# Loop order of the split-precision projection matmuls on the tensor engine: token blocks taken in pairs inside `group`

A Trainium2 kernel in raw Bass, reviewed for correctness before it was run.

## The reference

~~~python
import math
import jax, jax.numpy as jnp
from jax import lax
import numpy as np
D_MODEL = 1024
BATCH = 1
SEQ = 512
DEPTH = 2
DIFF_HEADS = 4
DIFF_QK_DIM = 32
DIFF_V_DIM = 64
MLA_HEADS = 6
MLA_Q_RANK = 256
MLA_KV_RANK = 128
MLA_NOPE_DIM = 64
MLA_ROPE_DIM = 32
MLA_V_DIM = 64
DIL_HEADS = 6
DIL_HEAD_DIM = 64
DIL_PAIRS = ((128, 1), (512, 4), (2048, 16))
BAND_BLOCK = 64
Q_BLOCK = 128
ROPE_THETA = 10000.0
A_QK_WIDTH = DIFF_HEADS * 2 * DIFF_QK_DIM
A_WIDTH = DIFF_HEADS * DIFF_V_DIM
B_WIDTH = MLA_HEADS * MLA_V_DIM
C_WIDTH = DIL_HEADS * DIL_HEAD_DIM
MIX_WIDTH = A_WIDTH + B_WIDTH + C_WIDTH
IN_WIDTH = 2 * A_QK_WIDTH + A_WIDTH + MLA_Q_RANK + MLA_KV_RANK + MLA_ROPE_DIM + 3 * C_WIDTH
PEER_HEADS = 8
PEER_N_KEYS = 128
PEER_N_EXPERTS = PEER_N_KEYS * PEER_N_KEYS
PEER_QUERY_DIM = 256
PEER_HALF_DIM = PEER_QUERY_DIM // 2
PEER_TOPK = 16
PEER_CHUNK = 128
DEEPNORM_ALPHA = (2 * DEPTH) ** 0.25
DEEPNORM_BETA = (8 * DEPTH) ** -0.25
LN_EPS = 1e-5
NEG_INF = -1e30
kernel_name = 'hybrid_diff_mla_dilated_peer_encoder'
def rms_norm(x, g):
    x32 = x.astype(jnp.float32)
    y = x32 * lax.rsqrt(jnp.mean(x32 * x32, axis=-1, keepdims=True) + LN_EPS)
    return (y * g.astype(jnp.float32)).astype(x.dtype)
def layer_norm(x, g, b):
    x32 = x.astype(jnp.float32)
    xc = x32 - jnp.mean(x32, axis=-1, keepdims=True)
    var = jnp.mean(xc * xc, axis=-1, keepdims=True)
    y = xc * lax.rsqrt(var + LN_EPS) * g.astype(jnp.float32) + b.astype(jnp.float32)
    return y.astype(x.dtype)
def rope(t, pos):
    half = t.shape[-1] // 2
    inv_freq = jnp.exp(-math.log(ROPE_THETA) * jnp.arange(half, dtype=jnp.float32) / half)
    ang = pos.astype(jnp.float32)[:, None] * inv_freq[None, :]
    cos, sin = jnp.cos(ang), jnp.sin(ang)
    t32 = t.astype(jnp.float32)
    t1, t2 = t32[..., :half], t32[..., half:]
    return jnp.concatenate([t1 * cos - t2 * sin, t2 * cos + t1 * sin], axis=-1).astype(t.dtype)
def to_heads(t, n_heads):
    b, s, _ = t.shape
    return t.reshape(b, s, n_heads, -1).transpose(0, 2, 1, 3)
def from_heads(t):
    b, h, s, d = t.shape
    return t.transpose(0, 2, 1, 3).reshape(b, s, h * d)
def dense_attention(q, k, v, scale):
    b, h, s, dk = q.shape
    nb = s // Q_BLOCK
    qb = q.reshape(b, h, nb, Q_BLOCK, dk).transpose(2, 0, 1, 3, 4)
    def block(qi):
        sc = jnp.einsum('bhqd,bhkd->bhqk', qi, k, preferred_element_type=jnp.float32) * scale
        p = jax.nn.softmax(sc, axis=-1)
        return jnp.einsum('bhqk,bhkd->bhqd', p.astype(v.dtype), v)
    o = lax.map(block, qb)
    return o.transpose(1, 2, 0, 3, 4).reshape(b, h, s, v.shape[-1])
def banded_attention(q, k, v, half, scale):
    lead = q.shape[:-2]
    length, dk = q.shape[-2], q.shape[-1]
    dv = v.shape[-1]
    nb = -(-length // BAND_BLOCK)
    lp = nb * BAND_BLOCK
    span = BAND_BLOCK + 2 * half
    pad_q = [(0, 0)] * (q.ndim - 2) + [(0, lp - length), (0, 0)]
    pad_kv = [(0, 0)] * (q.ndim - 2) + [(half, half + lp - length), (0, 0)]
    qb = jnp.pad(q, pad_q).reshape(*lead, nb, BAND_BLOCK, dk)
    starts = jnp.arange(nb) * BAND_BLOCK
    idx = starts[:, None] + jnp.arange(span)[None, :]
    kb = jnp.take(jnp.pad(k, pad_kv), idx, axis=-2)
    vb = jnp.take(jnp.pad(v, pad_kv), idx, axis=-2)
    sc = jnp.einsum('...nqd,...nkd->...nqk', qb, kb, preferred_element_type=jnp.float32) * scale
    t = jnp.arange(BAND_BLOCK)[:, None]
    j = jnp.arange(span)[None, :]
    in_band = jnp.abs(j - half - t) <= half
    key_pos = starts[:, None, None] + j[None] - half
    mask = in_band[None] & (key_pos >= 0) & (key_pos < length)
    sc = jnp.where(mask, sc, NEG_INF)
    lse = jax.nn.logsumexp(sc, axis=-1)
    p = jnp.exp(sc - lse[..., None])
    o = jnp.einsum('...nqk,...nkd->...nqd', p.astype(v.dtype), vb)
    o = o.reshape(*lead, lp, dv)[..., :length, :]
    lse = lse.reshape(*lead, lp)[..., :length]
    return o, lse
def to_strided(t, dil):
    b, h, s, d = t.shape
    return t.reshape(b, h, s // dil, dil, d).swapaxes(2, 3)
def diff_attention(q, k, v, lam, subln_g, lambda_init, pos):
    b, s, _ = q.shape
    q = rope(to_heads(q, 2 * DIFF_HEADS), pos).reshape(b, DIFF_HEADS, 2, s, DIFF_QK_DIM)
    k = rope(to_heads(k, 2 * DIFF_HEADS), pos).reshape(b, DIFF_HEADS, 2, s, DIFF_QK_DIM)
    v = to_heads(v, DIFF_HEADS)
    scale = DIFF_QK_DIM ** -0.5
    o1 = dense_attention(q[:, :, 0], k[:, :, 0], v, scale)
    o2 = dense_attention(q[:, :, 1], k[:, :, 1], v, scale)
    lam32 = lam.astype(jnp.float32)
    lam_full = (jnp.exp(jnp.sum(lam32[0] * lam32[1])) - jnp.exp(jnp.sum(lam32[2] * lam32[3]))
                + lambda_init)
    o = o1 - lam_full.astype(o1.dtype) * o2
    o = rms_norm(o, subln_g) * (1.0 - lambda_init)
    return from_heads(o)
def mla_attention(c_q, c_kv, k_rope, q_norm_g, kv_norm_g, w_uq, w_ukv, pos):
    b, s, _ = c_q.shape
    q = to_heads(rms_norm(c_q, q_norm_g) @ w_uq, MLA_HEADS)
    q = jnp.concatenate([q[..., :MLA_NOPE_DIM], rope(q[..., MLA_NOPE_DIM:], pos)], axis=-1)
    kv = to_heads(rms_norm(c_kv, kv_norm_g) @ w_ukv, MLA_HEADS)
    k_nope, v = kv[..., :MLA_NOPE_DIM], kv[..., MLA_NOPE_DIM:]
    k_pe = rope(k_rope[:, None], pos)
    k = jnp.concatenate([k_nope, jnp.broadcast_to(k_pe, (b, MLA_HEADS, s, MLA_ROPE_DIM))], axis=-1)
    o = dense_attention(q, k, v, (MLA_NOPE_DIM + MLA_ROPE_DIM) ** -0.5)
    return from_heads(o)
def dilated_attention(q, k, v, pos):
    b, s, _ = q.shape
    q = rope(to_heads(q, DIL_HEADS), pos)
    k = rope(to_heads(k, DIL_HEADS), pos)
    v = to_heads(v, DIL_HEADS)
    scale = DIL_HEAD_DIM ** -0.5
    outs, lses = [], []
    for window, dil in DIL_PAIRS:
        half = window // (2 * dil)
        o, lse = banded_attention(to_strided(q, dil), to_strided(k, dil), to_strided(v, dil), half, scale)
        outs.append(o.swapaxes(2, 3).reshape(b, DIL_HEADS, s, DIL_HEAD_DIM))
        lses.append(lse.swapaxes(2, 3).reshape(b, DIL_HEADS, s))
    wts = jax.nn.softmax(jnp.stack(lses), axis=0)
    o = jnp.einsum('pbhs,pbhsd->bhsd', wts.astype(v.dtype), jnp.stack(outs))
    return from_heads(o)
def peer_ffn(x, w_q, sub_keys, u, v):
    b, s, d = x.shape
    xt = x.reshape(-1, PEER_CHUNK, d)
    kk = PEER_TOPK
    def chunk(xc):
        c = xc.shape[0]
        q = (xc @ w_q).reshape(c, PEER_HEADS, 2, PEER_HALF_DIM)
        sc = jnp.einsum('chpd,hpnd->chpn', q, sub_keys, preferred_element_type=jnp.float32)
        top_s, top_i = lax.top_k(sc, kk)
        cand = top_s[:, :, 0, :, None] + top_s[:, :, 1, None, :]
        cand_s, cand_i = lax.top_k(cand.reshape(c, PEER_HEADS, kk * kk), kk)
        i1 = jnp.take_along_axis(top_i[:, :, 0], cand_i // kk, axis=-1)
        i2 = jnp.take_along_axis(top_i[:, :, 1], cand_i % kk, axis=-1)
        experts = i1 * PEER_N_KEYS + i2
        gates = jax.nn.softmax(cand_s, axis=-1)
        ue = jnp.take(u, experts, axis=0)
        ve = jnp.take(v, experts, axis=0)
        act = jax.nn.gelu(jnp.einsum('chkd,cd->chk', ue, xc), approximate=False)
        return jnp.einsum('chk,chkd->cd', gates.astype(xc.dtype) * act, ve)
    return lax.map(chunk, xt).reshape(b, s, d)
def setup_inputs(seed: int = 0) -> dict:
    key = jax.random.key(seed)
    ks = jax.random.split(key, 17)
    def nrm(k, shape, scale):
        return jax.random.normal(k, shape, jnp.float32) * scale
    L = DEPTH
    return {
        'x': nrm(ks[0], (BATCH, SEQ, D_MODEL), 1.0),
        'w_in': nrm(ks[1], (L, D_MODEL, IN_WIDTH), D_MODEL ** -0.5),
        'diff_lambda': nrm(ks[2], (L, 4, DIFF_QK_DIM), 0.1),
        'diff_subln_g': 1.0 + nrm(ks[3], (L, DIFF_V_DIM), 0.02),
        'mla_q_norm_g': 1.0 + nrm(ks[4], (L, MLA_Q_RANK), 0.02),
        'mla_kv_norm_g': 1.0 + nrm(ks[5], (L, MLA_KV_RANK), 0.02),
        'mla_w_uq': nrm(ks[6], (L, MLA_Q_RANK, MLA_HEADS * (MLA_NOPE_DIM + MLA_ROPE_DIM)), MLA_Q_RANK ** -0.5),
        'mla_w_ukv': nrm(ks[7], (L, MLA_KV_RANK, MLA_HEADS * (MLA_NOPE_DIM + MLA_V_DIM)), MLA_KV_RANK ** -0.5),
        'w_o': nrm(ks[8], (L, MIX_WIDTH, D_MODEL), MIX_WIDTH ** -0.5 * DEEPNORM_BETA),
        'ln1_g': 1.0 + nrm(ks[9], (L, D_MODEL), 0.02),
        'ln1_b': nrm(ks[10], (L, D_MODEL), 0.02),
        'peer_w_q': nrm(ks[11], (L, D_MODEL, PEER_HEADS * PEER_QUERY_DIM), D_MODEL ** -0.5),
        'peer_sub_keys': nrm(ks[12], (L, PEER_HEADS, 2, PEER_N_KEYS, PEER_HALF_DIM), PEER_HALF_DIM ** -0.5),
        'peer_u': nrm(ks[13], (L, PEER_N_EXPERTS, D_MODEL), D_MODEL ** -0.5),
        'peer_v': nrm(ks[14], (L, PEER_N_EXPERTS, D_MODEL), DEEPNORM_BETA),
        'ln2_g': 1.0 + nrm(ks[15], (L, D_MODEL), 0.02),
        'ln2_b': nrm(ks[16], (L, D_MODEL), 0.02),
    }
def reference(x, w_in, diff_lambda, diff_subln_g, mla_q_norm_g, mla_kv_norm_g, mla_w_uq, mla_w_ukv,
              w_o, ln1_g, ln1_b, peer_w_q, peer_sub_keys, peer_u, peer_v, ln2_g, ln2_b):
    pos = jnp.arange(x.shape[1], dtype=jnp.int32)
    sizes = (A_QK_WIDTH, A_QK_WIDTH, A_WIDTH, MLA_Q_RANK, MLA_KV_RANK, MLA_ROPE_DIM,
             C_WIDTH, C_WIDTH, C_WIDTH)
    cuts = np.cumsum(sizes)[:-1].tolist()
    for l in range(DEPTH):
        lambda_init = 0.8 - 0.6 * math.exp(-0.3 * (l + 1))
        h = x @ w_in[l]
        a_q, a_k, a_v, b_cq, b_ckv, b_kr, c_q, c_k, c_v = jnp.split(h, cuts, axis=-1)
        out_a = diff_attention(a_q, a_k, a_v, diff_lambda[l], diff_subln_g[l], lambda_init, pos)
        out_b = mla_attention(b_cq, b_ckv, b_kr, mla_q_norm_g[l], mla_kv_norm_g[l],
                              mla_w_uq[l], mla_w_ukv[l], pos)
        out_c = dilated_attention(c_q, c_k, c_v, pos)
        mix = jnp.concatenate([out_a, out_b, out_c], axis=-1) @ w_o[l]
        x = layer_norm(DEEPNORM_ALPHA * x + mix, ln1_g[l], ln1_b[l])
        ffn = peer_ffn(x, peer_w_q[l], peer_sub_keys[l], peer_u[l], peer_v[l])
        x = layer_norm(DEEPNORM_ALPHA * x + ffn, ln2_g[l], ln2_b[l])
    return x
_drawn_inputs = setup_inputs
def setup_inputs(seed=0):
    import zlib
    import numpy as np
    out = dict(_drawn_inputs(seed))
    spreads = {}
    factors = {'diff_subln_g': 2.941, 'mla_q_norm_g': 5.79, 'mla_kv_norm_g': 5.149}
    for name, (base, spread) in spreads.items():
        noise = np.random.default_rng([zlib.crc32(name.encode()), seed]).standard_normal(out[name].shape)
        drawn = base * np.exp(spread * noise) if base else spread * noise
        out[name] = __import__('jax').numpy.asarray(drawn.astype(out[name].dtype))
    for name, factor in factors.items():
        out[name] = (out[name] * factor).astype(out[name].dtype)
    return out
~~~

## The kernel before

This version passed the check below.

Parts that the change does not touch are left out, as marked.

~~~python
import math
from contextlib import ExitStack
import numpy as np
import concourse.bass as bass
from concourse import mybir
F32 = mybir.dt.float32
F32R = mybir.dt.float32r
U32 = mybir.dt.uint32
BF16 = mybir.dt.bfloat16
ALU = mybir.AluOpType
ACT = mybir.ActivationFunctionType
AX_X = mybir.AxisListType.X
ds = bass.ds
P = 128
L = 2
T = 512
D = 1024
TB = T // P
DC = D // P
AH, ADK, ADV = 4, 32, 64
BH, BNOPE, BROPE, BV = 6, 64, 32, 64
QR, KVR = 256, 128
CH, CDK = 6, 64
A_W, C_W = AH * ADV, CH * CDK
COL_AQ, COL_AK, COL_AV = 0, 256, 512
COL_CQ = 768
COL_CKV = COL_CQ + QR
COL_KR = COL_CKV + KVR
COL_C = COL_KR + BROPE
IN_W = COL_C + 3 * C_W
UQ_W = BH * (BNOPE + BROPE)
UKV_W = BH * (BNOPE + BV)
PH, NK, TOPK = 8, 128, 16
NEXP = NK * NK
ALPHA = (2 * L) ** 0.25
LN_EPS = 1e-5
IN_G, IN_N = 8, IN_W // 8
O_G, O_N = 4, D // 4
W_PER = IN_G + O_G
JA, JB, JC = 2 * AH, BH, CH
JOBS = JA + JB + JC
DK = BNOPE + BROPE
VD = 64
MAPS = JOBS * TB
QB = 2 * PH
EB = NEXP // P
ST_PER = QB + 2 * EB
UNITS = TB * PH
WIN, WIN_T = 8, T // 8
GRP = 4
RING = 2
BODY_T = 16
GROUPS = BODY_T // GRP
BODIES = WIN_T // BODY_T
WIN_D = WIN // 2 - 1
T_D = 2 * WIN_D * WIN_T
assert IN_G * IN_N == IN_W and 2 * UNITS + 2 * WIN * BODIES == EB
PRIME = 2
LN_D = TB - 1
BIG = 1.0e30
NEG = -3.0e38
MASK_W = T + 3 * P
# ... lines 63 to 75 left out
def build(nc, a, out):
# ... lines 77 to 89 left out
    x_tok = keep.tile("x_tok", [P, TB, D], F32)
    t_hi = keep.tile("t_hi", [P, DC, T], F32R)
    t_lo = keep.tile("t_lo", [P, DC, T], F32R)
    ident = keep.tile("ident", [P, P], F32)
    iota = keep.tile("iota", [P, P], F32)
    zeros = keep.tile("zeros", [P, T], F32)
    zeros_bf = zeros[:].bitcast(BF16)
    neg_max = keep.tile("neg_max", [P, 2], F32)
    row_sum = keep.tile("row_sum", [P, 2, TB], F32)
    row_inv = keep.tile("row_inv", [P, 2, TB], F32)
    lat_sq = keep.tile("lat_sq", [P, 2, TB], F32)
    lat_rms = keep.tile("lat_rms", [P, 2, TB], F32)
    lat_inv = keep.tile("lat_inv", [P, 2, TB], F32)
    sub_sq = keep.tile("sub_sq", [P, TB * AH], F32)
    sub_rms = keep.tile("sub_rms", [P, TB * AH], F32)
    sub_inv = keep.tile("sub_inv", [P, TB * AH], F32)
    lam_dot = keep.tile("lam_dot", [P, 2], F32)
    lam_exp = keep.tile("lam_exp", [P, 2], F32)
    lam_neg = keep.tile("lam_neg", [P, 2], F32)
    bn = keep.tile("bn", [P, TB, 2, 6], F32)
    mean_var = keep.tile("mean_var", [P, TB, 2], F32)
    ln_dev = keep.tile("ln_dev", [P, TB], F32)
    ln_inv = keep.tile("ln_inv", [P, TB], F32)
    ln_shift = keep.tile("ln_shift", [P, TB], F32)
    eps = keep.tile("eps", [P, 1], F32)
    warm = keep.tile("warm", [P, 1], F32)
    att = Region(keep.end)
    h = att.tile("h", [P, TB, IN_W], F32)
    w_raw = att.tile("w_raw", [P, 2, DC * IN_N], F32)
# ... lines 119 to 121 left out
    q_b = att.tile("q_b", [P, TB, UQ_W], F32)
    kv_b = att.tile("kv_b", [P, TB, UKV_W], F32)
    o_all = att.tile("o_all", [P, TB, JOBS * VD], F32)
    w_uq = att.tile("w_uq", [P, 2, UQ_W], F32)
    w_ukv = att.tile("w_ukv", [P, UKV_W], F32)
    g_lat = att.tile("g_lat", [P, 4], F32)
    rope32 = att.tile("rope32", [P, 2, TB, 32], F32)
    rope64 = att.tile("rope64", [P, 2, TB, 64], F32)
    rope_a = att.tile("rope_a", [P, 2, TB, 2, ADK], F32)
    mask = att.tile("mask", [P, MASK_W], F32)
    lam_in = att.tile("lam_in", [P, 4, ADK], F32)
    sub_g = att.tile("sub_g", [P, ADV], F32)
    lam_c = att.tile("lam_c", [P, 2], F32)
    w_split = Region(att.end)
    w_hi = w_split.tile("w_hi", [P, 2, DC * IN_N], F32R)
    w_lo = w_split.tile("w_lo", [P, 2, DC * IN_N], F32R)
    hd = Region(att.end)
    lat_t = hd.tile("lat_t", [P, 3, T], F32)
    rq = hd.tile("rq", [P, 2, TB, 2, DK], F32)
    q_a, k_a = (nc.alloc_sbuf_tensor_at(n, [P, 2, T], F32R, offset=hd.end + k * 2 * T * 4)
                for k, n in enumerate(("q_a", "k_a")))
    q_t = hd.tile("q_t", [P, 2, T], F32)
    k_t = hd.tile("k_t", [P, 2, T], F32)
    v_s = hd.tile("v_s", [P, 2, TB, VD], F32)
    sc_s = hd.tile("sc_s", [P, 2], F32)
    masked = hd.tile("masked", [P, 2, T], F32)
    probs = hd.tile("probs", [P, 2, T], F32)
    p_t = hd.tile("p_t", [P, TB, TB, P], F32)
    rt_a = hd.tile("rt_a", [P, TB, 2, 64], F32)
    rt_b = hd.tile("rt_b", [P, TB, 2, 64], F32)
    rot = rt_a[:, :, :, 0:ADK]
    kpe = hd.tile("kpe", [P, TB, BROPE], F32)
# ... lines 154 to 156 left out
    st_raw = pr.tile("st_raw", [P, 2, DC * P], F32)
    st_hi = pr.tile("st_hi", [P, 2, DC, P], F32R)
    st_lo = pr.tile("st_lo", [P, 2, DC, P], F32R)
    h_out = pr.tile("h_out", [P, 2, T], F32)
    shared = pr.end
    keys = pr.tile("keys", [P, QB, NK], F32)
    pq = pr.tile("pq", [P, 2, T], F32)
    scores = pr.tile("scores", [P, UNITS, 2, NK], F32)
    tk = Region(pr.end)
    opt16 = tk.tile("opt16", [P, 2, TOPK, TOPK], BF16)
    wk = tk.tile("wk", [P, 2, NK], F32)
    wk2 = tk.tile("wk2", [P, 2, NK], F32)
    v16 = tk.tile("v16", [P, 2, TOPK], F32)
    x16 = tk.tile("x16", [P, 2, TOPK], U32)
    x16f = tk.tile("x16f", [P, 2, TOPK], F32)
    cand = tk.tile("cand", [P, TOPK, TOPK], F32)
    cand2 = tk.tile("cand2", [P, TOPK * TOPK], F32)
    c16 = tk.tile("c16", [P, TOPK], F32)
    ci = tk.tile("ci", [P, TOPK], U32)
    cab = tk.tile("cab", [P, 2, TOPK], U32)
    cabf = tk.tile("cabf", [P, 2, TOPK], BF16)
    eq = tk.tile("eq", [P, 2, TOPK, TOPK], F32)
    c_all = tk.tile("c_all", [P, UNITS, TOPK], F32)
    i_all = tk.tile("i_all", [P, 2, UNITS * TOPK], F32)
    e_all = tk.tile("e_all", [P, UNITS, TOPK], F32)
    c_top = tk.tile("c_top", [P, UNITS], F32)
    z_all = tk.tile("z_all", [P, 2, UNITS], F32)
    gb = Region(shared)
    i_t = gb.tile("i_t", [P, 2, T], F32)
    g_hl = gb.tile("g_hl", [P, T, 2], F32R)
    oh_2 = gb.tile("oh_2", [P, BODY_T, P], F32R)
    oh_1 = gb.tile("oh_1", [P, BODY_T, 2, P], F32R)
    iota_ps_bank, eq_bank = 6, 7
    vp = Region(ln_rows_at + 2 * D * 4)
    g_in = vp.tile("g_in", [P, 2, T_D], F32)
    h_in = vp.tile("h_in", [P, 2, T], F32)
    w_f = vp.tile("w_f", [P, 2, T], F32)
    wt_hi = vp.tile("wt_hi", [P, 2, T], F32R)
    wt_lo = vp.tile("wt_lo", [P, 2, T], F32R)
    g_rest = vp.tile("g_rest", [P, RING, NK, GRP], F32)
    ga = Region((limit - 2 * NK * WIN_T * 4) // 64 * 64)
    g_stage = ga.tile("g_stage", [P, 2, NK, WIN_T], F32)
    assert vp.end <= ga.start and gb.end <= ln_rows_at + 2 * D * 4
    ps = ctx.enter_context(nc.psum_tensor("ps", [P, 8, 512], F32))
    gates_d = nc.dram_tensor("gates_d", [EB, P, T_D], F32, kind="Internal").ap()
    gelu_d = nc.dram_tensor("gelu_d", [EB, P, T], F32, kind="Internal").ap()
    def sem(name):
        return ctx.enter_context(nc.semaphore(name))
# ... lines 205 to 215 left out
    wc_hi, wc_lo = sem("wc_hi"), sem("wc_lo")
    pj_ps, pj_act, pj_dve, pj_res = sem("pj_ps"), sem("pj_act"), sem("pj_dve"), sem("pj_res")
    lat_ss, lat_sd, lat_ready, lat_tr, lat_ev, lat_ps, lat_qev, lat_kev = (sem(n) for n in (
        "lat_ss", "lat_sd", "lat_ready", "lat_tr", "lat_ev", "lat_ps", "lat_qev", "lat_kev"))
# ... lines 220 to 316 left out
    def _(pool):
# ... lines 318 to 325 left out
        with pool.Fori(0, L) as l:
            def rest_group(n, s, size):
                pool.wait_ge(wc_hi, W_PER * l + n + 1)
                nc.gpsimd.tensor_tensor(w_lo[:, s, 0:size], w_raw[:, s, 0:size], w_hi[:, s, 0:size].bitcast(F32),
                                        ALU.subtract).then_inc(wc_lo, 1)
            with pool.Fori(0, IN_G // 2) as i:
                for s in range(2):
                    rest_group(2 * i + s, s, DC * IN_N)
            pool.wait_ge(pj_act, IN_G * 2 * (l + 1) + 2 * PRIME)
            pool.wait_ge(pj_dve, IN_G * 2 * (l + 1) + 2 * PRIME)
# ... lines 336 to 340 left out
            def rotate(dst, src, first, second, table, w):
# ... lines 342 to 349 left out
                step.done(nc.gpsimd.tensor_tensor(dst, ta, tb_, ALU.add))
            def rotate_pair(dst, col, width, j, w, table):
                v = h[:, :, col:col + 2 * width].rearrange("p t (k f) -> p t k f", k=2)
                half = w // 2
                rotate(dst, v[:, :, :, ds(j * w, w)], v[:, :, :, ds(j * w, half)],
                       v[:, :, :, ds(j * w + half, half)], table, w)
            def finish(j, s, dk, v_src):
                step.wait_apart(waited)
                nc.gpsimd.memset(sc_s[:, s:s + 1], 1.0 if dk is None else -dk ** -0.5).then_inc(rope_done, 1)
                if v_src is None:
                    return
                pool.wait_ge(pv_done, JOBS * l + j + 1)
# ... lines 362 to 364 left out
            with pool.Fori(0, AH) as i:
                for s in range(2):
# ... lines 367 to 370 left out
                    step.wait_apart(waited)
                    third = [slice(k * ADK, (k + 1) * ADK) for k in range(3)]
                    step.done(nc.gpsimd.tensor_copy(rq[:, s, :, :, third[0]].bitcast(F32R), rot))
                    step.done(nc.gpsimd.tensor_copy(rq[:, s, :, 0, third[2]].bitcast(F32R), rot[:, :, 0]))
# ... lines 375 to 422 left out
            pool.wait_ge(o_ev, JOBS * l + JA + PRIME)
            pair = o_all[:, :, 0:JA * VD].rearrange("p t (h k d) -> p t h k d", h=AH, k=2)
            lam = lam_neg[:, 1:2].unsqueeze(2).unsqueeze(3).to_broadcast([P, TB, AH, ADV])
            step.done(nc.gpsimd.tensor_tensor(o_f, pair[:, :, :, 1], lam, ALU.mult))
            step.wait()
            step.done(nc.gpsimd.tensor_tensor(o_f, o_f, pair[:, :, :, 0], ALU.add))
            step.wait()
            nc.gpsimd.tensor_tensor(o_q, o_f, o_f, ALU.mult).then_inc(sub_q, 1)
# ... lines 431 to 434 left out
            for k in range(O_G):
                rest_group(IN_G + k, k % 2, DC * O_N)
            def norm_tail(u):
                xs = x_tok[:, TB - 1]
# ... lines 439 to 478 left out
    def _(act):
# ... lines 480 to 491 left out
        with act.Fori(0, L) as l:
            def round_chunks(u):
                for c in range(DC):
                    act.wait_ge(tr_ps, DC * (3 * l + u) + c + 1)
                    nc.scalar.copy(t_hi[:, c], ps[:, c]).then_inc(tr_hi, 1)
            def round_group(n, s, size):
                act.wait_ge(s_wraw[s], 16 * (W_PER // 2 * l + (n - s) // 2 + 1))
                act.wait_ge(pj_ps, TB * (W_PER * l + n + 1))
                nc.scalar.copy(w_hi[:, s, 0:size], w_raw[:, s, 0:size]).then_inc(wc_hi, 1)
            def keep_h(n, s):
                for tb in range(TB // 2):
                    act.wait_ge(pj_ps, (W_PER * l + n) * TB + tb + 1 + PRIME * TB)
                    nc.scalar.copy(h[:, tb, ds(n * IN_N, IN_N)], ps[:, TB * s + tb, 0:IN_N]).then_inc(pj_act, 1)
            round_group(0, 0, DC * IN_N)
            round_chunks(0)
            with act.Fori(0, IN_G // 2 - 1) as i:
                round_group(2 * i + 1, 1, DC * IN_N)
                keep_h(2 * i, 0)
                round_group(2 * i + 2, 0, DC * IN_N)
                keep_h(2 * i + 1, 1)
            round_group(IN_G - 1, 1, DC * IN_N)
            act.wait_ge(lat_ss, l + 1)
            nc.scalar.activation(lat_rms[:, 0], lat_sq[:, 0], ACT.Sqrt, bias=eps[:], scale=1.0 / QR)
# ... lines 515 to 541 left out
            def job(j, s, ahead):
                exponent(j, s, 2)
                if ahead is not None:
                    scale_q(j + 1, 1 - s, ahead)
                exponent(j, s, 3)
                keep_pt(j, 1)
                if ahead is not None:
                    exponent(j + 1, 1 - s, 0)
                    exponent(j + 1, 1 - s, 1)
# ... lines 551 to 566 left out
            act.wait_ge(mix_ready, l + 1)
            round_group(IN_G, 0, DC * O_N)
            round_chunks(1)
            for k in range(1, O_G):
                round_group(IN_G + k, k % 2, DC * O_N)
            def round_block(m, s):
                act.wait_ge(s_straw[s], (ST_PER // 2 * l + m + 1) * 16)
# ... lines 574 to 667 left out
    def _(dve):
# ... lines 669 to 682 left out
        with dve.Fori(0, L) as l:
            at = per * l
            def rest_chunks(u):
                for c in range(DC):
                    dve.wait_ge(tr_hi, DC * (3 * l + u) + c + 1)
                    nc.vector.tensor_tensor(t_lo[:, c], ps[:, c], t_hi[:, c].bitcast(F32),
                                            ALU.subtract).then_inc(tr_lo, 1)
            def rest_block(n):
# ... lines 691 to 694 left out
            def keep_h(n, s):
                for tb in range(TB // 2, TB):
                    dve.wait_ge(pj_ps, (W_PER * l + n) * TB + tb + 1 + PRIME * TB)
                    nc.vector.tensor_copy(h[:, tb, ds(n * IN_N, IN_N)], ps[:, TB * s + tb, 0:IN_N]).then_inc(pj_dve, 1)
            rest_chunks(0)
# ... lines 700 to 713 left out
            for tb in range(TB):
                for k, (c0, w) in enumerate(((COL_CQ, QR), (COL_CKV, KVR))):
                    src = h[:, tb, c0:c0 + w]
                    ins = nc.vector.tensor_tensor_reduce(out=lat_n[:, tb, k * QR:k * QR + w], in0=src, in1=src,
# ... lines 718 to 723 left out
            for tb in range(TB):
                for k, (c0, w) in enumerate(((COL_CQ, QR), (COL_CKV, KVR))):
                    ins = nc.vector.tensor_scalar(lat_n[:, tb, k * QR:k * QR + w], h[:, tb, c0:c0 + w],
                                                  lat_inv[:, k, tb:tb + 1], None, ALU.mult)
# ... lines 728 to 768 left out
            def job(j, s, kind, ahead, before=True):
                score(j, 2, kind)
                keep_pt(j, 0)
                if ahead is not None:
                    keep_k(j + 1, 1 - s, ahead)
                score(j, 3, kind)
                if before:
                    invert_sums(j - 1, 1 - s)
                if ahead is not None:
                    score(j + 1, 0, ahead)
                if before:
                    finish(j - 1, 1 - s)
                keep_pt(j, 2)
                if ahead is not None:
                    score(j + 1, 1, ahead)
            keep_k(0, 0, "A")
# ... lines 785 to 814 left out
            for k in range(O_G):
# ... lines 816 to 821 left out
                for tb in range(TB):
                    dve.wait_ge(pj_ps, (W_PER * l + IN_G + k) * TB + tb + 1 + PRIME * TB)
                    xs = x_tok[:, tb, k * O_N:(k + 1) * O_N]
                    nc.vector.scalar_tensor_tensor(out=xs, in0=xs, scalar=ALPHA, in1=ps[:, TB * (k % 2) + tb, 0:O_N],
# ... lines 826 to 904 left out
                    eq[:], eq[:], x16f[:].unsqueeze(2).to_broadcast([P, 2, TOPK, TOPK]), ALU.mult))
                step.wait()
                step.done(nc.vector.tensor_reduce(i_all[:, :, ds(i * TOPK, TOPK)], eq[:], AX_X, ALU.add))
                step.wait()
                assert step.n == n_unit
            at = at + n_unit * UNITS
            step.at(at)
            step.done(nc.vector.tensor_copy(c_top[:].unsqueeze(2), c_all[:, :, 0:1]))
            step.wait()
            nc.vector.tensor_tensor(c_all[:], c_all[:], c_top[:].unsqueeze(2).to_broadcast([P, UNITS, TOPK]),
                                    ALU.subtract).then_inc(gate_sub, 1)
            dve.wait_ge(gate_exp, l + 1)
            step.done(nc.vector.tensor_reduce(z_all[:, 0], e_all[:], AX_X, ALU.add))
            step.wait()
            step.done(nc.vector.reciprocal(z_all[:, 1], z_all[:, 0]))
            step.wait()
            nc.vector.tensor_tensor(e_all[:], e_all[:], z_all[:, 1].unsqueeze(2).to_broadcast([P, UNITS, TOPK]),
                                    ALU.mult).then_inc(gate_ready, 1)
            dve.wait_ge(sel_act, 3 * (l + 1))
            step.done(nc.vector.tensor_tensor(g_hl[:, :, 1], ps[:, 7], g_hl[:, :, 0].bitcast(F32), ALU.subtract))
            iota_ps = ps[:, iota_ps_bank, 0:P]
            step.done(nc.vector.tensor_copy(iota_ps, iota[:]))
            step.wait_apart(waited)
            assert step.n == n_gate
            at = at + n_gate
            eq_ps = ps[:, eq_bank].rearrange("p (t n) -> p t n", t=GRP)
            steps_n = iota_ps.unsqueeze(1).to_broadcast([P, GRP, P])
            with dve.Fori(0, WIN * BODIES) as body:
                for g in range(GROUPS):
                    def chosen(k):
                        return i_t[:, k, ds(body * BODY_T + GRP * g, GRP)].unsqueeze(2).to_broadcast([P, GRP, P])
                    dve.wait_ge(oh_ready, T // GRP * l + GROUPS * body + g + 1)
                    dve.sem_inc(waited, 1)
                    nc.vector.tensor_tensor(eq_ps, steps_n, chosen(0), ALU.is_equal).then_inc(eq_ready, 1)
                    dve.wait_ge(g_tok, T // GRP * l + GROUPS * body + g + 1)
                    dve.sem_inc(waited, 1)
                    nc.vector.tensor_tensor(oh_2[:, GRP * g:GRP * (g + 1)], steps_n, chosen(1), ALU.is_equal)
                    dve.wait_ge(eq_ready, T // GRP * l + GROUPS * body + g + 1)
                    gates = g_hl[:, ds(body * BODY_T + GRP * g, GRP)].bitcast(F32)
                    nc.vector.tensor_tensor(oh_1[:, GRP * g:GRP * (g + 1)],
                                            eq_ps.unsqueeze(2).to_broadcast([P, GRP, 2, P]),
                                            gates.unsqueeze(3).to_broadcast([P, GRP, 2, P]),
                                            ALU.mult).then_inc(oh_ready, 1)
            dve.wait_ge(g_sum, T // GRP * (l + 1) - GROUPS + RING)
            for g in range(GROUPS):
                dve.wait_ge(g_ev, T // GRP * (l + 1) - GROUPS + g + 1 + RING)
                t0 = (BODIES - 1) * BODY_T + GRP * g
                dst = g_stage[:, 1, :, t0:t0 + GRP]
                nc.vector.tensor_tensor(dst, dst, parts_of(g)[:, 1], ALU.add).then_inc(g_sum, 1)
            def gated(b, s):
                i = (b - s) // 2
                dve.wait_ge(s_gh[s], (EB // 2 * l + i + 1) * 32)
                dve.wait_ge(g_sum, T // GRP * (l + 1) + RING)
                nc.vector.tensor_tensor(w_f[:, s, 0:T_D], g_in[:, s], h_in[:, s, 0:T_D], ALU.mult)
                nc.vector.tensor_tensor(
                    w_f[:, s, T_D:T].rearrange("p (w o t) -> p w o t", w=2, o=1), g_stage[:, :, ds(b, 1), :],
                    h_in[:, s, T_D:T].rearrange("p (w o t) -> p w o t", w=2, o=1), ALU.mult).then_inc(wt_f, 1)
                dve.wait_ge(wt_h, EB * l + b + 1)
                nc.vector.tensor_tensor(wt_lo[:, s], w_f[:, s], wt_hi[:, s].bitcast(F32), ALU.subtract).then_inc(wt_l, 1)
            gated(0, 0)
            with dve.Fori(0, EB // 2 - 1) as i:
                gated(2 * i + 1, 1)
                rest_block(2 * i + QB + EB + 2)
                gated(2 * i + 2, 0)
            gated(EB - 1, 1)
            for tb in range(TB + 1):
                if tb < TB:
                    if tb < TB - 1:
                        dve.wait_ge(v_rows, (TB - 1) * l + tb + 1)
                    else:
                        dve.wait_ge(st_used, ST_PER * (l + 1) + PRIME)
                    xs = x_tok[:, tb]
                    nc.vector.scalar_tensor_tensor(
                        out=xs, in0=xs, scalar=ALPHA, in1=ps[:, 2 * tb:2 * tb + 2].rearrange("p b n -> p (b n)"),
                        op0=ALU.mult, op1=ALU.add).then_inc(ffn_done, 1)
                if tb > 0:
                    dve.wait_ge(ffn_done, TB * l + tb)
                    for half in range(2):
                        last = row_stats(tb - 1, half)
            layer_norm(1, at, last)
    @block.tensor
    def _(pe):
        pe.sem_inc(pj_ps, PRIME * TB)
        pe.sem_inc(qk_tr, PRIME)
        pe.sem_inc(pt_ps, PRIME)
        pe.sem_inc(pv_done, PRIME)
        pe.sem_inc(st_used, PRIME)
        pe.sem_inc(g_tok, GROUPS)
        pe.wait_ge(s_x, 3 * 16)
        pe.wait_ge(consts_set, 2)
        def product(dst, lhs, rhs, first, last):
            nc.tensor.matmul(dst, lhs[0], rhs[0], start=first, stop=False)
            nc.tensor.matmul(dst, lhs[0], rhs[1], start=False, stop=False)
            return nc.tensor.matmul(dst, lhs[1], rhs[0], start=False, stop=last)
        with pe.Fori(0, L) as l:
            def turn(src, norms=None):
                for tb in range(TB):
                    if norms is not None and tb < LN_D:
                        pe.wait_ge(ln_done, LN_D * norms + tb + 1)
                    elif norms is not None:
                        pe.wait_ge(ln_tail, norms + 1)
                    for c in range(DC):
                        last = nc.tensor.transpose(ps[:, c, tb * P:(tb + 1) * P], src[:, tb, c * P:(c + 1) * P],
                                                   ident[:])
                        if tb == TB - 1:
                            last.then_inc(tr_ps, 1)
            def split_chunk(u, c):
                pe.wait_ge(tr_lo, DC * (3 * l + u) + c + 1)
            def group(n, s, width, operand=None):
                pe.wait_ge(wc_lo, W_PER * l + n + 1 + PRIME)
                for tb in range(TB):
                    rows = slice(tb * P, (tb + 1) * P)
                    for c in range(DC):
                        if operand is not None and tb == 0:
                            split_chunk(operand, c)
                        cols = slice(c * width, (c + 1) * width)
                        last = product(ps[:, TB * s + tb, 0:width], (t_hi[:, c, rows], t_lo[:, c, rows]),
                                       (w_hi[:, s, cols], w_lo[:, s, cols]), c == 0, c == DC - 1)
                    last.then_inc(pj_ps, 1)
            turn(x_tok, 2 * l)
            def in_pair(i, operand=None):
                for s in range(2):
                    n = 2 * i + s
                    pe.wait_ge(pj_act, 2 * (IN_G * l + n + 1))
                    pe.wait_ge(pj_dve, 2 * (IN_G * l + n + 1))
                    group(n, s, IN_N, operand if s == 0 else None)
            in_pair(0, 0)
            with pe.Fori(1, IN_G // 2) as i:
                in_pair(i)
            pe.wait_ge(lat_ready, l + 1)
            pe.wait_ge(pj_act, 2 * (IN_G * (l + 1) - 1) + 2 * PRIME)
            pe.wait_ge(pj_dve, 2 * (IN_G * (l + 1) - 1) + 2 * PRIME)
            for k in range(3):
                for tb in range(TB):
                    last = nc.tensor.transpose(ps[:, k, tb * P:(tb + 1) * P], lat_n[:, tb, k * P:(k + 1) * P], ident[:])
                last.then_inc(lat_tr, 1)
            pe.wait_ge(s_lay, 16 * 10 * (l + 1))
            pe.wait_ge(lat_ev, 3 * (l + 1))
            pe.wait_ge(pj_act, 2 * IN_G * (l + 1) + 2 * PRIME)
            pe.wait_ge(pj_dve, 2 * IN_G * (l + 1) + 2 * PRIME)
            for tb in range(TB):
                bank = 4 * ((tb + 1) % 2)
                rows = slice(tb * P, (tb + 1) * P)
                if tb >= 2:
                    pe.wait_ge(lat_qev, TB * l + tb - 1)
                    pe.wait_ge(lat_kev, TB * l + tb - 1)
                w = UQ_W // 2
                for half in range(2):
                    for k in range(2):
                        last = nc.tensor.matmul(ps[:, bank + half, 0:w], lat_t[:, k, rows],
                                                w_uq[:, k, half * w:(half + 1) * w], start=k == 0, stop=k == 1)
                last.then_inc(lat_ps, 1)
                w = UKV_W // 2
                for half in range(2):
                    last = nc.tensor.matmul(ps[:, bank + 2 + half, 0:w], lat_t[:, 2, rows],
                                            w_ukv[:, half * w:(half + 1) * w], start=True, stop=True)
                last.then_inc(lat_ps, 1)
            pe.wait_ge(lat_qev, TB * (l + 1))
            pe.wait_ge(lat_kev, TB * (l + 1))
            def turn_qk(j, s):
                pe.wait_ge(rope_done, JOBS * l + j + 1)
                for k in range(2):
                    for tb in range(TB):
                        last = nc.tensor.transpose(ps[0:DK, 4 + k, tb * P:(tb + 1) * P], rq[:, s, tb, k], ident[:])
                last.then_inc(qk_tr, 1)
            def score(j, s, qb, split):
                if qb == 0:
                    pe.wait_ge(q_ev, JOBS * l + j + 1 + PRIME)
                    pe.wait_ge(k_ev, JOBS * l + j + 1 + PRIME)
                pe.wait_ge(s_min, MAPS * l + TB * j + qb + 1)
                q, k = (q_a, k_a) if split else (q_t, k_t)
                nc.tensor.matmul(ps[:, qb % 2], q[0:DK, s, qb * P:(qb + 1) * P], k[0:DK, s], start=True,
                                 stop=True).then_inc(s_ps, 1)
            def turn_p(j, qb):
                pe.wait_ge(s_exp, MAPS * l + TB * j + qb + 1 + PRIME)
                pe.wait_ge((pt_dve, pt_act)[qb % 2], 2 * (JOBS * l + j) + qb // 2 + 1)
                for k in range(TB):
                    last = nc.tensor.transpose(ps[:, 2 + qb % 2, k * P:(k + 1) * P],
                                               probs[:, qb % 2, k * P:(k + 1) * P], ident[:])
                last.then_inc(pt_ps, 1)
            def values(i, s, qb, split):
                j = 2 * i + s
                if qb == 0:
                    pe.wait_ge(o_ev, JOBS * l + j + 1)
                    if not split:
                        pe.wait_ge(v_ready, (JOBS - JA) * l + (j - JA) + 1)
                pe.wait_ge((pt_dve, pt_act)[qb % 2], 2 * (JOBS * l + j) + qb // 2 + 1 + 1)
                for k in range(TB):
                    v = h[:, k, ds(i * ADV + COL_AV, ADV)] if split else v_s[:, s, k]
                    last = nc.tensor.matmul(ps[:, 6 + s, qb * VD:(qb + 1) * VD], p_t[:, qb, k], v, start=k == 0, stop=k == TB - 1)
                if qb == TB - 1:
                    last.then_inc(pv_done, 1)
            def job(i, s, split, ahead, before=None):
                j = 2 * i + s
                last_i = i if s else i - 1
                score(j, s, 2, split)
                turn_p(j, 0)
                if before is not None:
                    values(last_i, 1 - s, 2, before)
                if ahead is not None:
                    turn_qk(j + 1, 1 - s)
                score(j, s, 3, split)
                turn_p(j, 1)
                if before is not None:
                    values(last_i, 1 - s, 3, before)
                if ahead is not None:
                    score(j + 1, 1 - s, 0, ahead)
                turn_p(j, 2)
                values(i, s, 0, split)
                if ahead is not None:
                    score(j + 1, 1 - s, 1, ahead)
                turn_p(j, 3)
                values(i, s, 1, split)
            turn_qk(0, 0)
            score(0, 0, 0, True)
            score(0, 0, 1, True)
            job(0, 0, True, True)
            job(0, 1, True, True, True)
            with pe.Fori(1, JA // 2 - 1) as i:
                job(i, 0, True, True, True)
                job(i, 1, True, True, True)
            job(JA // 2 - 1, 0, True, True, True)
            job(JA // 2 - 1, 1, True, False, True)
            job(JA // 2, 0, False, False, True)
            job(JA // 2, 1, False, False, False)
            with pe.Fori(JA // 2 + 1, JOBS // 2 - 1) as i:
                job(i, 0, False, False, False)
                job(i, 1, False, False, False)
            job(JOBS // 2 - 1, 0, False, False, False)
# ... lines 1134 to 1143 left out
            pe.wait_ge(s_keys, 16 * (l + 1))
            def stationary(m, s, dst, operand=None):
                pe.wait_ge(st_l[s], ST_PER // 2 * l + m + 1 + 1)
                for c in range(DC):
                    if operand is not None:
                        split_chunk(operand, c)
                    last = product(dst, (st_hi[:, s, c], st_lo[:, s, c]), (t_hi[:, c], t_lo[:, c]), c == 0,
                                   c == DC - 1)
                last.then_inc(st_used, 1)
            def key_scores(f, s):
                pe.wait_ge(pq_ready, QB * l + f + 1)
                pe.wait_ge(sc_ev, QB * l + f + 1)
                for tb in range(TB):
                    rows = slice(tb * P, (tb + 1) * P)
                    last = nc.tensor.matmul(ps[:, 2 + s, tb * NK:(tb + 1) * NK], pq[:, s, rows],
                                            keys[:, ds(f, 1)].rearrange("p o n -> p (o n)"), start=True, stop=True)
                last.then_inc(sc_ps, 1)
            def query_pair(i, operand=None):
                for s in range(2):
                    stationary(i, s, ps[:, s], operand if s == 0 else None)
                for s in range(2):
                    key_scores(2 * i + s, s)
# ... lines 1166 to 1176 left out
            for k in range(3):
                src = e_all[:].rearrange("p u k -> p (u k)") if k == 2 else i_all[:, k]
                for tb in range(TB):
                    last = nc.tensor.transpose(ps[:, 5 + k, tb * P:(tb + 1) * P], src[:, tb * P:(tb + 1) * P], ident[:])
                last.then_inc(sel_tr, 1)
            experts(UNITS, 1)
            def spread(body, g, last=False):
                if last and g >= RING:
                    pe.wait_ge(g_sum, T // GRP * l + GROUPS * body + g + 1)
                else:
                    pe.wait_ge(g_ev, T // GRP * l + GROUPS * body + g + 1)
                pe.wait_ge(oh_ready, T // GRP * l + GROUPS * body + g + 1 + 1)
                for k in range(GRP):
                    dst = ps[:, 2 + 2 * (g % RING) + k // 2, k % 2 * 2 * P:(k % 2 + 1) * 2 * P]
                    last = nc.tensor.matmul(dst, oh_2[:, GRP * g + k],
                                            oh_1[:, GRP * g + k].rearrange("p h n -> p (h n)"), start=True, stop=True)
                last.then_inc(g_tok, 1)
# ... lines 1194 to 1202 left out
            for bank in range(8):
                nc.tensor.matmul(ps[:, bank], zeros_bf[:, 0:P], zeros_bf[:, 0:T], start=True, stop=True,
                                 skip_group_check=True)
            def gather(i, s, final=False):
# ... lines 1207 to 1210 left out
                for tb in range(TB):
                    rows = slice(tb * P, (tb + 1) * P)
                    for w, v in ((wt_hi, v_hi), (wt_hi, v_lo), (wt_lo, v_hi)):
                        for half in range(2):
                            last = nc.tensor.matmul(ps[:, 2 * tb + half], w[:, s, rows],
                                                    v[:, half * 512:(half + 1) * 512], start=False, stop=True,
                                                    skip_group_check=True)
                    if final and tb < TB - 1:
                        last.then_inc(v_rows, 1)
                last.then_inc(st_used, 1)
# ... lines 1221 to 1225 left out
    ctx.close()
def rope_table(width):
    half = width // 2
    inv = np.exp(np.float32(-math.log(10000.0)) * np.arange(half, dtype=np.float32) / np.float32(half))
    ang = np.arange(T, dtype=np.float32)[:, None] * inv.astype(np.float32)[None, :]
    cos, sin = np.cos(ang), np.sin(ang)
    both = np.stack([np.concatenate([cos, cos], 1), np.concatenate([-sin, sin], 1)])
    return np.ascontiguousarray(both.reshape(2, TB, P, width).transpose(2, 0, 1, 3).astype(np.float32))
def mask_table():
    delta = np.abs(np.arange(MASK_W)[None, :] - 3 * P - np.arange(P)[:, None])
# ... lines 1236 to 1238 left out
def kernel(**inputs):
# ... lines 1240 to 1248 left out
    arrays = {
        "x": x["x"].reshape(TB, P, D).transpose(1, 0, 2),
        "ident": np.eye(P, dtype=np.float32),
        "iota": np.tile(np.arange(P, dtype=np.float32), (P, 1)),
# ... lines 1253 to 1261 left out
        "peer_keys": x["peer_sub_keys"].transpose(0, 4, 1, 2, 3).reshape(L, P, QB, NK),
        "peer_u": x["peer_u"].reshape(L, EB, P, DC, P).transpose(0, 1, 4, 3, 2).reshape(L, EB, P, DC * P),
        "peer_v": x["peer_v"].reshape(L, EB, P, D),
    }
    nc = bacc.Bacc("TRN2", target_bir_lowering=False, num_devices=1)
    arrays = {f"in_{k}": np.ascontiguousarray(v) for k, v in arrays.items()}
    aps = {k[3:]: nc.dram_tensor(k, v.shape, mybir.dt.from_np(v.dtype), kind="ExternalInput").ap()
           for k, v in arrays.items()}
    out = nc.dram_tensor("out_tokens", (TB, P, D), F32, kind="ExternalOutput").ap()
# ... lines 1271 to 1274 left out
~~~

## The change

`group` multiplies the transposed activations by one column group of a projection weight, as three float32r products (hi·hi, hi·lo, lo·hi) per 128-row chunk. The change takes the four token blocks in two pairs and moves the pair to the innermost loop. Consecutive matmuls then go to two different PSUM banks and share one moving operand, instead of piling 24 matmuls in a row onto one bank. Each block still sees the same 24 products in the same order, and still signals `pj_ps` once on its last matmul.

~~~diff
--- before.py
+++ after.py
@@ -1011,17 +1011,21 @@
             def split_chunk(u, c):
                 pe.wait_ge(tr_lo, DC * (3 * l + u) + c + 1)
             def group(n, s, width, operand=None):
                 pe.wait_ge(wc_lo, W_PER * l + n + 1 + PRIME)
-                for tb in range(TB):
-                    rows = slice(tb * P, (tb + 1) * P)
+                for pair in range(TB // 2):
+                    blocks = (2 * pair, 2 * pair + 1)
                     for c in range(DC):
-                        if operand is not None and tb == 0:
+                        if operand is not None and pair == 0:
                             split_chunk(operand, c)
                         cols = slice(c * width, (c + 1) * width)
-                        last = product(ps[:, TB * s + tb, 0:width], (t_hi[:, c, rows], t_lo[:, c, rows]),
-                                       (w_hi[:, s, cols], w_lo[:, s, cols]), c == 0, c == DC - 1)
-                    last.then_inc(pj_ps, 1)
+                        for k, (t, w) in enumerate(((t_hi, w_hi), (t_hi, w_lo), (t_lo, w_hi))):
+                            for tb in blocks:
+                                last = nc.tensor.matmul(ps[:, TB * s + tb, 0:width], t[:, c, tb * P:(tb + 1) * P],
+                                                        w[:, s, cols], start=c == 0 and k == 0,
+                                                        stop=c == DC - 1 and k == 2)
+                                if c == DC - 1 and k == 2:
+                                    last.then_inc(pj_ps, 1)
             turn(x_tok, 2 * l)
             def in_pair(i, operand=None):
                 for s in range(2):
                     n = 2 * i + s
~~~

## The check

The check is the build for the chip, then a run in the instruction-level simulator with its race detector on. The run must end, and the outputs must be finite and agree with the reference within bounds. The ways it can end:

A. it passes
B. a data race: two accesses to the same memory (SBUF, PSUM or DRAM) that nothing orders, a PSUM bank conflict among them
C. a semaphore race: a wait that different increments can meet, or an increment or clear that is not ordered with a wait and can change what the wait sees
D. deadlock or hang: instructions wait on each other for ever, whether the build finds the cycle, the simulator stops, or the run times out
E. NaN or inf turns up in an output or on the way
F. wrong values: finite, but they differ from the reference by more than the check allows
G. a read of memory that was never written or still holds another tile's data, or an access out of bounds
H. the build refuses the kernel: no space, an operand or instruction that the hardware rules do not allow, or a check of the builder such as low-precision accumulation
I. the chip stops the program with an error

## The review, before the run

**Bank reuse against the transposed chunks (highest risk).** `turn` fills all eight banks: `nc.tensor.transpose(ps[:, c, tb * P:(tb + 1) * P], ...)`. Chunk c occupies the whole of bank c, 512 fp32 columns.

Two engines then read each bank. ScalarE runs `nc.scalar.copy(t_hi[:, c], ps[:, c])`, and VectorE runs `nc.vector.tensor_tensor(t_lo[:, c], ps[:, c], ...)`, which increments `tr_lo`. The only thing that tells the tensor engine a bank is drained is `split_chunk`: `pe.wait_ge(tr_lo, DC * (3 * l + u) + c + 1)`.

Group 0 runs with `operand=0` and s = 0, so it writes banks 0 to 3.
- Old order: only tb = 0 ran during the chunk waits, and it wrote only bank 0, free after chunk 0. Bank 1 was first written after c = 7 had been waited for.
- New order: pair 0 has `blocks = (0, 1)`. At c = 0 the tensor engine waits for `tr_lo` ≥ 24l + 1, which covers chunk 0 alone. It then issues k = 0 into `ps[:, 0, 0:292]` and at once into `ps[:, 1, 0:292]` with `start=True`.
- Bank 1 still holds chunk 1. Its VectorE read signals `tr_lo` ≥ 24l + 2, which is waited for only at c = 1, after three matmuls have been issued into bank 1.

**Can another wait cover it?**
- `wc_lo` for n = 0 follows ScalarE's `round_group(0, 0, ...)`, which precedes `round_chunks(0)` in program order. It says nothing about chunk 1.
- `pj_act` and `pj_dve` need 2 at l = 0, and the priming exceeds that. At l = 1 they need 18, and layer 0 has left 20.
- `tr_lo` ≥ 24l + 1 implies that chunk 0's ScalarE copy is done. ScalarE then starts chunk 1 while VectorE is still on chunk 0, and VectorE's chunk 1 read comes after the increment being waited for.

Nothing therefore orders the matmul write to bank 1 after either the ScalarE or the VectorE read of it. In layer 0 the Pool split of the weights may delay the tensor engine enough to hide the overlap in time. In layer 1 the weight halves can be ready before the transposes, so the matmul can start right after chunk 0. The accesses are unordered either way.

The Trainium skill's PSUM page says that two engines on one bank and quadrant at once is a collision with wrong data. Even without simultaneity, chunk 1's columns 0 to 291 would be overwritten before being split. The output projection very likely has the same hole: ScalarE runs `round_chunks(1)` for it, though its `group` call lies in the omitted lines.

**Checked and found safe.**
- Pair 1 (banks 2 and 3) starts after c = 7 has been waited for, so all chunks are drained.
- Group 1 (banks 4 to 7) follows group 0 in program order, so it is also safe.
- `pj_ps` gets one increment per block at c = 7, k = 2, in order tb = 0, 1, 2, 3. That is four per group, as before, so `keep_h` and `round_group` thresholds still hold.
- Two accumulation groups are open at once, but in different banks. A `start=True` clears bits only in its own bank, so the sums survive.
- `start` is true only at c = 0, k = 0 and `stop` only at c = 7, k = 2. Each block gets exactly 24 products in the old order, so numerics are unchanged.
- Slices `t[:, c, tb * P:(tb + 1) * P]` and `w[:, s, cols]` match the old ones; width 292 fits a bank.
- `stationary(..., operand)` writes only bank 0 while chunks drain, and it is unchanged.
- No new wait is added and no increment moves behind a wait, so no new cycle appears.

**Least trusted place:** `for tb in blocks` under `split_chunk(operand, c)` at pair = 0, c = 0, where bank 1 is written. Waiting for chunk 1 before the first write to bank 1 would repair it.

Chances: A 4%, B 88%, C 1%, D 1%, E 1%, F 3%, G 1%, H 1%, I 0%.

Forecast: B

## The result

The version failed with a data race.

~~~text
PsumBankConflict: PSUM bank conflict (core 0): PE WRITE(ps) and the earlier Activation READ(ps) both use PSUM bank 1, partitions 0-31, and nothing orders them: the earlier instruction is Activation instruction #3 and engine PE is only synchronized with Activation instructions through #2. Two engines may not access one 2048-byte PSUM bank within the same 32-partition quadrant at the same time, reads included and whether or not their bytes overlap (here partitions 0-127 on Activation and 0-127 on PE): the bank is one single-ported RAM per partition and the hardware does not arbitrate. On trn2 the NEFF runs to completion and NRT reports TRAINIUM_NC_ERROR_TYPE_PSUM_COLLISION (NRT_EXEC_COMPLETED_WITH_ERR, code 1004), a colliding read can return corrupted data and a colliding Activation or DVE write is mostly dropped; measured for every pairing of a PE write, an Activation read or write and a DVE read or write in one block, clean across quadrants and across banks. Order the two with a semaphore wait, or put them on different banks. (neuron-cc's scheduler fences such pairs, in a pass concourse does not run; Tile serializes the accesses to each PSUM bank.)
Prior Instruction I-1454 : ACT TensorCopy wait:S[tr_ps]>=R[Activation_tmp_1451] out=[dt.float32r@t_hi_50_set+512:[[4096, 128], [1, 512]]] in=[dt.float32@ps_set+512:[[4096, 128], [1, 512]]]  update:S[tr_hi]++1
Current Instruction I-4893 :  PE Matmult out=[dt.float32@ps_set+512:[[4096, 128], [1, 292]]] in=[dt.float32r@w_hi_91_set:[[4672, 128], [1, 292]], dt.float32r@t_hi_50_set+128:[[4096, 128], [1, 128]]] start_tensor_calc=True stop_tensor_calc=False tile_size=(128, 128) tile_position=(0, 0) 
~~~

## The repair

A later version passed the same check. Against the failing version:

~~~diff
--- before.py
+++ after.py
@@ -1010,19 +1010,19 @@
                             last.then_inc(tr_ps, 1)
             def split_chunk(u, c):
                 pe.wait_ge(tr_lo, DC * (3 * l + u) + c + 1)
             def group(n, s, width, operand=None):
                 pe.wait_ge(wc_lo, W_PER * l + n + 1 + PRIME)
                 for pair in range(TB // 2):
                     blocks = (2 * pair, 2 * pair + 1)
                     for c in range(DC):
                         if operand is not None and pair == 0:
-                            split_chunk(operand, c)
+                            split_chunk(operand, min(c + 1, DC - 1))
                         cols = slice(c * width, (c + 1) * width)
                         for k, (t, w) in enumerate(((t_hi, w_hi), (t_hi, w_lo), (t_lo, w_hi))):
                             for tb in blocks:
                                 last = nc.tensor.matmul(ps[:, TB * s + tb, 0:width], t[:, c, tb * P:(tb + 1) * P],
                                                         w[:, s, cols], start=c == 0 and k == 0,
                                                         stop=c == DC - 1 and k == 2)
                                 if c == DC - 1 and k == 2:
                                     last.then_inc(pj_ps, 1)
             turn(x_tok, 2 * l)
~~~

## Why

**The lines.** `turn` leaves chunk c of the transposed activations in bank c: `ps[:, c, tb * P:(tb + 1) * P]`. Each bank then has two readers. ScalarE runs `nc.scalar.copy(t_hi[:, c], ps[:, c]).then_inc(tr_hi, 1)`. VectorE waits on `tr_hi`, runs `nc.vector.tensor_tensor(t_lo[:, c], ps[:, c], ...)` and increments `tr_lo`.

Before the matmuls of group 0, the tensor engine learns that a bank is drained only from `pe.wait_ge(tr_lo, DC * (3 * l + u) + c + 1)`. That one wait does two jobs: it says that the operand chunk is ready, and that bank c may be overwritten.

The old loop had one token block per pass over c. With s = 0, block 0 wrote bank 0, and banks 1 to 3 were first written after the wait for c = 7. The change adds `blocks = (2 * pair, 2 * pair + 1)` and puts `for tb in blocks` inside the c loop. At pair = 0, c = 0 the wait is still for chunk 0 alone, yet the second matmul goes to bank 1 with `start=True`.

**The message.** The operands of the matmul identify it:
- Width 292 is `IN_N` (2336 / 8), so this is the input projection.
- `w_hi` at offset 0 gives s = 0, c = 0.
- `t_hi` at +128 gives chunk 0, block 1.
- `ps` at +512 is bank 1, and `start_tensor_calc=True` is c == 0, k == 0.

The prior instruction reads `ps` at +512 and writes `t_hi` at +512, so it is ScalarE's copy of chunk 1. `tr_lo` for chunk 0 implies `tr_hi` for chunk 0, so the tensor engine is synchronized with ScalarE up to that copy and no further. This fits "only synchronized with Activation instructions through #2", with the chunk 1 copy as #3. VectorE's read of bank 1 comes later still and is equally unordered; the message reports one conflict.

**The repair.** It is one line: `split_chunk(operand, min(c + 1, DC - 1))`. At c = 0 the tensor engine now waits for `tr_lo` at DC·3l + 2 when u = 0. That count needs VectorE to have finished chunk 1, and VectorE waited for ScalarE's copy of chunk 1. Both readers of bank 1 are therefore done before its first write. Bank 0 is covered too, because VectorE handles the chunks in order. This is a real ordering of the accesses, so it cures the race and does not merely silence the check.

The clamp is needed. Without it, c = 7 would wait for a ninth chunk, which only the next round of transposes supplies, and the tensor engine issues that round later. That variant was not run.

For c from 1 to 6 the repair asks for one chunk more than the banks or operands require, since banks 0 and 1 are already free. Waiting for chunk 1 at c = 0 and for chunk c afterwards would also close the race (not run).

The repair keeps both blocks inside the c loop, which is what exposed bank 1 early. The order of the k and tb loops within one pass over c, the `start` and `stop` conditions and the two `pj_ps` increments per pair also stay as they were and are not the fault.

**Not settled.** The call of `group` for the output projection is in lines left out. If it passes an operand with s = 0 and no wait in those lines covers bank 1, it had the same hole and the same line repairs it. How far the accesses would overlap in time, and what either order costs, is not shown.

## On a chip

Yes, it can do harm: the Trainium skill's PSUM page says that a tensor-engine write and a ScalarE or VectorE read of one bank and quadrant at once raise a collision error and can give the reader wrong data. By the code, a matmul that lands before those reads also replaces columns 0 to 291 of chunk 1, so `t_hi` and `t_lo` would hold partial products without any simultaneous access. Whether the timing brings either about on a given run is not shown.

## The review in hindsight

The forecast was right, and it named the pair of accesses that the tool reported. The deciding step was to number the banks on both sides of one wait: chunk c is bank c for the readers, block tb is bank `TB * s + tb` for the writer. At c = 0 the new order then writes "into `ps[:, 1, 0:292]` with `start=True`" after a wait that covers chunk 0 alone.

The second useful step was to try the other waits of `in_pair` and `group`, `wc_lo` by program order and `pj_act` and `pj_dve` with real counts, and to show that none of them reaches ScalarE's copy of chunk 1. It also kept apart the lack of ordering and the timing that might hide an overlap.

The suggested remedy, waiting for chunk 1 before the first write to bank 1, is what the repair achieves at c = 0.

## What to carry to other kernels

When a loop is reordered, list for each wait everything that it protected: here one wait covered both the readiness of an operand and the release of a PSUM bank, and for bank 1 the second no longer held. Tabulate, for the first trip, which banks are written after which semaphore value, and compare that with which readers of those banks the value implies. Keeping the order of the products within each output block shows that each sum is formed from the same terms in the same order; it says nothing about when an output bank is first overwritten.
